# A change to a kernel

A Trainium2 kernel in raw Bass. Each change is traced through the code before it is run; then its result is given, and at the end why.

## The inputs

From the reference program:

~~~python
D_MODEL = 1024
BATCH = 1
SEQ = 512
DEPTH = 2
N_MIXERS = 2
MIX_WIDTH = D_MODEL
X_WIDTH = D_MODEL // 4
N_X_HEADS = 4
X_HEAD_DIM = X_WIDTH // N_X_HEADS
SEQ_MIX_WIDTH = MIX_WIDTH - X_WIDTH
LIN_HEAD_DIM = 128
N_LIN_HEADS = SEQ_MIX_WIDTH // LIN_HEAD_DIM
CONV_WIDTH = 4
CHUNK = 64
SB_HEAD_DIM = 64
N_SB_HEADS = SEQ_MIX_WIDTH // SB_HEAD_DIM
SB_BLOCK = 128
N_MEM = 256
D_FF = 4 * D_MODEL
EPS = 1e-6
N_A_LAYERS = (DEPTH + 1) // 2
N_B_LAYERS = DEPTH // 2
IN_A = 4 * SEQ_MIX_WIDTH + 2 * N_LIN_HEADS + X_WIDTH
IN_B = 3 * SEQ_MIX_WIDTH + X_WIDTH
DEPTH_2 = 1
HG_HEADS = 8
HG_DK = 128
HG_DV = D_MODEL // HG_HEADS
HG_KW = HG_HEADS * HG_DK
HG_VW = HG_HEADS * HG_DV
HG_CHUNK = 32
CONV_WIDTH_2 = D_MODEL
CONV_K = 31
IN_SIZES = (HG_KW, HG_KW, HG_VW, HG_VW, CONV_WIDTH_2, CONV_WIDTH_2, D_MODEL, D_MODEL)
IN_SPLITS = tuple(int(s) for s in np.cumsum(IN_SIZES)[:-1])
N_IN = sum(IN_SIZES)
PEER_HEADS = 8
PEER_NKEYS = 128
PEER_EXPERTS = PEER_NKEYS * PEER_NKEYS
def setup_inputs(seed=0):
    out = dict(first_inputs(seed))
    for name, value in second_inputs(seed + 1).items():
        if name != "x":
            out[name + "_2"] = value
    return out
def setup_inputs(seed=0):
    import zlib
    import numpy as np
    out = dict(_drawn_inputs(seed))
    spreads = {}
    factors = {'mem_norm': 3.521,
     'dt_bias_a': 8.0,
     'ada_b_2': 7.698,
     'norm1_g_2': 8.0,
     'lb_logits_2': 3.765,
     'hg_norm_g_2': 8.0,
     'conv_b_2': 64.0,
     'conv_ln_g_2': 64.0,
     'conv_ln_b_2': 64.0,
     'norm2_g_2': 40.023,
     'final_g_2': 7.812}
    for name, (base, spread) in spreads.items():
        noise = np.random.default_rng([zlib.crc32(name.encode()), seed]).standard_normal(out[name].shape)
        drawn = base * np.exp(spread * noise) if base else spread * noise
        out[name] = jnp.asarray(drawn.astype(out[name].dtype))
    for name, factor in factors.items():
        out[name] = (out[name] * factor).astype(out[name].dtype)
    return out
~~~

## The kernel

This version passes the check below. Parts that the changes do not touch are left out, as marked.

~~~python
from contextlib import ExitStack
import concourse.bass as bass
from concourse import mybir
F32 = mybir.dt.float32
F32R = mybir.dt.float32r
U32 = mybir.dt.uint32
ALU = mybir.AluOpType
ACT = mybir.ActivationFunctionType
AX_X = mybir.AxisListType.X
P = 128
SEQ = 512
D = 1024
DT = D // P
# ... lines 14 to 21 left out
LH = MW // P
# ... lines 23 to 30 left out
HH = 8
# ... lines 32 to 36 left out
RING = 4
# ... lines 38 to 43 left out
class Tile:
    def __init__(self, sem, n, bank, use):
        self.sem, self.n, self.bank, self.use = sem, n, bank, use
# ... lines 47 to 49 left out
        self.slot, self.load, self.before = slot, load, before
        self.then = None
def build(nc, a, out):
    ctx = ExitStack()
    with ctx:
# ... lines 55 to 59 left out
        X = sb("residual", [P, DT, SEQ])
        with nc.sbuf_tensor("split_normed", [P, DT, SEQ], F32R) as split_H:
# ... lines 62 to 65 left out
        with nc.sbuf_tensor("split_arena", [P, ARENA], F32R) as split_arena:
# ... lines 67 to 91 left out
        sqb = sb("squares", [P, 2, SEQ])
        rstd = sb("rstd", [P, 2, SEQ])
        small6 = sb("head_scalars", [LH, 2])
        psum = [ctx.enter_context(nc.psum_tensor(f"bank{i}", [P, 512], F32)) for i in range(8)]
# ... lines 96 to 103 left out
        def region(off, tiles, width=SEQ):
            return arena[:, off:off + tiles * width].rearrange("p (t n) -> p t n", n=width)
        landed = [sem(f"weights_landed{i}") for i in range(RING)]
        half_done = sem("half_unit_done")
        psum_full = sem("psum_full")
        bank_out = [sem(f"bank_read{i}") for i in range(8)]
# ... lines 110 to 119 left out
        def aux(bank):
            count["aux"] += 1
            uses[bank] += 1
            return Tile(psum_full, count["aux"], bank, uses[bank])
# ... lines 124 to 149 left out
        def column_units(w, first, n, ada=False):
            us = []
# ... lines 152 to 159 left out
        norms = [aux(4)]
# ... lines 161 to 176 left out
        def split_units(us):
            for u in us:
                u.split = split_halves[0]
                split_halves[0] += 2
# ... lines 181 to 208 left out
        for g in range(LH // GH):
            d = {"prep": [[aux(4 * (j % 2) + b) for b in range(4)] for j in range(GH)], "X": [], "TX": [], "UX": []}
            for lv in range(LEVELS):
                d["X"].append([aux(2 * j) for j in range(GH)])
# ... lines 213 to 247 left out
        norms.append(aux(4))
# ... lines 249 to 267 left out
        norms.append(aux(4))
# ... lines 269 to 281 left out
        split_units(wide_units)
        ln_mean, ln_var = aux(5), aux(4)
        yb_units, yb_tiles = column_units(a["w_b_2"][0], 0, D // UNIT_N)
        zg_units, zg_tiles = [], []
        hg = []
        for h in range(HH):
            if h % 2 == 0:
                zg_units.append(unit(k_major(w2)[:, :, Z_G + P * h:Z_G + P * (h + 2)]))
            zg_tiles.append(half_tile(zg_units[-1], h % 2, h % 4))
            e = {"diag": aux(6)}
            if h:
                hg[h - 1]["kv"] = aux(6)
            e["lv"] = [aux(4 + lv % 2) for lv in range(LEVELS)]
            if h:
                hg[h - 1]["o"] = aux(7)
            e["kturn"], e["vturn"] = aux(6), aux(7)
            hg.append(e)
        hg[HH - 1]["kv"], hg[HH - 1]["o"] = aux(6), aux(7)
        zga_units, zga_tiles = column_units(w2, Z_GA, D // UNIT_N)
# ... lines 301 to 308 stand in the diff
        for g in range(PH // SG):
            for j in range(SG * g, SG * (g + 1)):
                pq_units.append(unit(wq[:, :, UNIT_N * j:UNIT_N * (j + 1)], slots=2))
                pq_tiles += [half_tile(pq_units[-1], h, (2 * j + h) % 4) for h in range(2)]
            if g == 0:
                tok_turns = [[aux(2 * (n % 2) + i) for i in range(2)] for n in range(TT)]
# ... lines 315 to 323 left out
        norms.append(aux(4))
# ... lines 325 to 350 left out
        def split_region(off, tiles, width=SEQ):
            return split_arena[:, off:off + tiles * width].rearrange("p (t n) -> p t n", n=width)
        mlp_w = [split_arena[:, i * HALVES * 1024:(i + 1) * HALVES * 1024].rearrange("p (s n) -> p s n", n=1024) for i in range(2)]
        M_HID = 2 * HALVES * 1024
        hid_hi, hid_lo = [split_region(M_HID + i * QT * SEQ, QT) for i in range(2)]
        in_hi, in_lo = [split_region(M_HID + (2 * QT + i * DT) * SEQ, DT) for i in range(2)]
# ... lines 357 to 371 left out
        PAD = CONV_B - 1
        glu = arena[:, 0:DT * (SEQ + PAD)].rearrange("p (t n) -> p t n", n=SEQ + PAD)
        yb_f = region(0, DT)
        A2 = DT * (SEQ + PAD)
        hq_f, hk_f, hb_f, hv_f = [region(A2 + i * DT * SEQ, DT) for i in range(4)]
        F2 = A2 + 4 * DT * SEQ
        hs_f = region(F2, 8)
        h_dif, h_pair, h_score = [hs_f[:, 2 * i:2 * i + 2, :] for i in range(3)]
# ... lines 380 to 386 stand in the diff
        pq_f = region(0, HP)
        key_rows = arena[:, F2:F2 + HP * P].rearrange("p (i d) -> p i d", d=P)
        rows = arena[:, HP * SEQ:HP * SEQ + GATHER * D].rearrange("p (s d) -> p s d", d=D)
        keys_t, score_s = ring[:, 2, :], ring[:, 3, :]
        work_a, work_b = [memk[:, i, :, :].rearrange("p t n -> p (t n)") for i in range(2)]
        h_tok = Y[:, :, :].rearrange("p a n -> p (a n)").rearrange("p (t d) -> p t d", d=D)
        y_acc = H[:, :, :].rearrange("p a n -> p (a n)").rearrange("p (t d) -> p t d", d=D)
        tk = sqb[:, :, :].rearrange("p a n -> p (a n)")
# ... lines 395 to 441 left out
        split_ready = sem("weight_split_ready")
        in_high = sem("input_high_ready")
        in_split = sem("input_split_ready")
# ... lines 445 to 447 left out
        mix_ready = sem("mix_ready")
# ... lines 449 to 468 left out
        merged = sem("merged_ready")
# ... lines 470 to 488 left out
        def full(eng, t):
            eng.wait_ge(t.sem, t.n)
        def have(eng, t):
            eng.wait_ge(bank_out[t.bank], t.use)
        def free(pe, t):
            if t.use > 1:
                pe.wait_ge(bank_out[t.bank], t.use - 1)
        pre_mlp = [2, 4]
        class Chain:
            def __init__(self, eng, s):
                self.eng, self.s, self.n = eng, s, 0
# ... lines 500 to 503 left out
            def link(self, ins):
                self.eng.wait_ge(self.s, self.mark(ins))
            def wait(self, n):
                self.eng.wait_ge(self.s, n)
# ... lines 508 to 513 left out
        def f32(ap):
            return ap.bitcast(F32)
        def blk(ap, n):
            return ap[:, n * P:(n + 1) * P]
        def raw(u):
            return ring[:, u.slot, :].rearrange("p (k n) -> p k n", n=UNIT_N)
# ... lines 520 to 539 left out
        def _(sp):
            sp.dma_start(x_rows, a["x"].rearrange("o (t p) d -> p (o t) d", p=P)).then_inc(s_x, 16)
            sp.dma_start(mem_rows, a["mem"].rearrange("o (t p) d -> p (o t) d", p=P)).then_inc(s_mem, 16)
            def load(u):
                if u.before:
                    sp.wait_ge(half_done, 2 * (u.before.u + 1))
                sp.dma_start(ring[:, u.slot, 0:u.src.shape[1] * u.cols].rearrange("p (k n) -> p k n", n=u.cols),
                             u.src).then_inc(landed[u.slot], 16)
            def load_mlp(l):
                up, down = k_major(a["w_up"][l]), k_major(a["w_down"][l])
                with sp.Fori(0, QUARTERS) as i:
                    for j, u in enumerate(mlps[l]["units"]):
                        src = (up[:, :, bass.ds(i * (4 * UNIT_N) + j * UNIT_N, UNIT_N)] if j < 4 else
                               down[:, bass.ds(i * QT, QT), (j - 4) * UNIT_N:(j - 3) * UNIT_N])
                        sp.wait_ge(half_done, i * 16 + 2 * (u.before.u + 1))
                        sp.dma_start(ring[:, u.slot, :].rearrange("p (k n) -> p k n", n=UNIT_N),
                                     src).then_inc(landed[u.slot], 16)
            for u in units[:mlps[0]["first"]]:
                load(u)
            load_mlp(0)
            for u in units[mlps[0]["first"] + 8 * QUARTERS:mlps[1]["first"]]:
                load(u)
# ... lines 562 to 568 stand in the diff
                load(u)
            for n in range(TT):
                have(sp, out_turn[n][0])
                have(sp, out_turn[n][1])
                sp.dma_start(out[0, n * P:(n + 1) * P, :], h_tok[:, n, :]).then_inc(stored, 16)
            sp.wait_ge(stored, 16 * TT)
        @block.gpsimd
        def _(pool):
# ... lines 577 to 581 left out
            def select(t, pattern, op, base, cm, fill):
                return pool.affine_select(out=t, in_=t, pattern=pattern, compare_op=op, fill=fill, base=base,
# ... lines 584 to 595 left out
            ch.link(pool.iota(iota_i[:], [[1, TOPK]], base=0, channel_multiplier=0))
            pool.tensor_copy(iota16[:], iota_i[:]).then_inc(s_const, 1)
            def scale_modulation(layer):
                for u in ada_units:
                    if u.layer == layer:
                        pool.wait_ge(landed[u.slot], 16 * u.load)
# ... lines 602 to 604 left out
            for g, d in enumerate(delta):
                for lv in range(LEVELS):
                    for j in range(GH):
                        if lv == 0:
                            have(pool, d["prep"][j][3])
                        else:
                            full(pool, d["X"][lv - 1][j])
# ... lines 612 to 615 left out
            def split_half(u, h, w, waits, at):
                part = raw(u)[:, :, h * P:(h + 1) * P]
                hi, lo = [x[:, (u.split + h) % w[0].shape[1], :].rearrange("p (k n) -> p k n", n=P) for x in w]
                for s_, v in waits:
                    pool.wait_ge(s_, v)
                pool.tensor_tensor(hi, part, bc_mid(ones[:], DT), ALU.mult).then_inc(split_hi, 1)
                pool.wait_ge(split_hi, at)
                pool.tensor_tensor(lo, part, f32(hi), ALU.subtract).then_inc(split_ready, 1)
            for l in range(DEPTH):
                if l:
                    scale_modulation(l)
                with pool.Fori(0, QUARTERS) as i:
                    for u in mlps[l]["units"]:
                        for h in range(2):
                            split_half(u, h, mlp_w, ((landed[u.slot], i * 32 + 16 * u.load),
                                                     (half_done, i * 16 + 2 * u.u + h + 1 - HALVES)),
                                       i * 16 + u.split + h + 1)
            for u in wide_units:
                for h in range(2):
                    split_half(u, h, wide_w, ((landed[u.slot], 16 * u.load), (half_done, 2 * u.u + h - 1)), u.split + h + 1)
            pool.wait_ge(cum_ready, 1)
            for h in range(HH):
                for lv in range(LEVELS):
# ... lines 639 to 643 left out
                        pool.wait_ge(h_pairs, r - 1 if lv >= 2 else h * LEVELS)
                    mid = b[:, :, half - 1:half].to_broadcast([P, SEQ // (2 * half), half])
                    pool.tensor_tensor(dif[:, :, 0:half], mid, b[:, :, 0:half], ALU.subtract)
                    pool.tensor_tensor(dif[:, :, half:], b[:, :, half:], mid, ALU.subtract).then_inc(h_sub, 1)
                if h:
# ... lines 649 to 654 stand in the diff
                for table in (a["peer_u_2"][0], a["peer_v_2"][0]):
                    if phase % 2 == 0 and n:
                        pool.wait_ge(odd_free, PH + n * NE // 2)
                    with pool.Fori(0, PH // 2) as i:
                        pool.wait_ge(pass_done, i * 9 + (phase * 36 + 1))
                        pool.wait_ge(id_ready, i + (n * (PH // 2) + 1))
                        pool.tensor_tensor(gate_pass[:], zeros[:, 0:1], zeros[:, 0:1], ALU.add).then_inc(pass_done, 1)
                        for half in range(2):
# ... lines 663 to 665 left out
                            for k in range(TOPK):
                                if k % 4 == 0:
# ... lines 668 to 673 left out
                                    pool.tensor_tensor(gate_pass[:], zeros[:, 0:1], zeros[:, 0:1], ALU.add).then_inc(
# ... lines 675 to 680 left out
        def _(pe):
            nrm = [0]
            def norm_sum(t, width=SEQ, sq=None):
                i = nrm[0]
                nrm[0] += 1
                free(pe, t)
                for k in range(DT):
                    pe.wait_ge(sq_ready, DT * i + k + 1)
                    m = pe.matmul(psum[t.bank][:, 0:width], ones[:], sq[:, k, :] if sq is not None else
                                  sqb[:, k % 2, 0:width], start=k == 0, stop=k == DT - 1)
                    if k < DT - 1:
                        m.then_inc(sq_used, 1)
                    else:
                        m.then_inc(psum_full, 1)
            def block_of(u, k, c, n=P):
                return ring[:, u.slot, k * u.cols + c:k * u.cols + c + n]
            def project(us, tiles, rhs, width=SEQ, ready=None):
                for j, u in enumerate(us):
                    pe.wait_ge(landed[u.slot], 16 * u.load)
                    for h in range(2):
                        t = tiles[2 * j + h]
                        free(pe, t)
                        for k in range(DT):
                            if ready and j == 0 and h == 0:
                                ready(k)
                            m = pe.matmul(psum[t.bank][:, 0:width], block_of(u, k, h * P), rhs[:, k, :],
                                          start=k == 0, stop=k == DT - 1)
                        m.then_inc(half_done, 1)
                    modulation(u.then)
            def modulation(u):
# ... lines 711 to 714 left out
                if c == 0:
                    free(pe, t)
                pe.wait_ge(mod_sum, u.ada + 1)
                for h in range(2):
                    pe.matmul(psum[t.bank][:, c + h:c + h + 1], mod_part[:, u.ada % 2, h * P:(h + 1) * P], ones[:, 0:1],
                              start=True, stop=True).then_inc(half_done, 1)
# ... lines 721 to 723 left out
            def turn(t, parts):
                free(pe, t)
# ... lines 726 to 731 left out
            def cross_attention(l):
                c = cross[l]
                q, kk, vv = memq_of[l], memk[:, l], memv[:, l]
                def scores(x):
                    r = slice((x % 2) * XD, (x % 2) * XD + XD)
                    for b in range(2):
                        t = c["sc"][x][b]
                        free(pe, t)
# ... lines 740 to 761 left out
            def head_sums(tiles, base):
                for i, t in enumerate(tiles):
                    free(pe, t)
                    pe.wait_ge(hs_ready, base + i + 1)
                    pe.matmul(psum[t.bank][:], ones[:], sqb[:, i % 2, :], start=True, stop=True).then_inc(psum_full, 1)
            def split_product(u, h, w, t, a_hi, a_lo, ready):
                hi, lo = [x[:, (u.split + h) % w[0].shape[1], :].rearrange("p (k n) -> p k n", n=P) for x in w]
                for k in range(DT):
                    ready(k)
                    pe.matmul(psum[t.bank][:], hi[:, k, :], a_hi[:, k, :], start=k == 0, stop=False)
                    pe.matmul(psum[t.bank][:], lo[:, k, :], a_hi[:, k, :], start=False, stop=False)
                    m = pe.matmul(psum[t.bank][:], hi[:, k, :], a_lo[:, k, :], start=False, stop=k == DT - 1)
                m.then_inc(half_done, 1)
            def mlp(l):
                m = mlps[l]
                with pe.Fori(0, QUARTERS) as i:
                    for j, u in enumerate(m["units"]):
                        up = j < 4
                        a_hi, a_lo = (in_hi, in_lo) if up else (hid_hi, hid_lo)
                        for h in range(2):
                            t = (m["up_tiles"] if up else m["down_tiles"])[2 * (j % 4) + h]
                            pe.wait_ge(split_ready, i * 16 + u.split + h + 1)
                            pe.wait_ge(bank_out[t.bank], i * 4 + (t.use - 1))
                            def ready(k):
                                if j == 0 and h == 0:
                                    pe.wait_ge(in_split, DT * l + k + 1)
# ... lines 788 to 804 left out
            for l in range(DEPTH):
                uk, uv = kv_units[l]
                project([uk], key_tiles[l], mem_n, NMEM, normed if l == 0 else None)
                pe.wait_ge(landed[uv.slot], 16 * uv.load)
                for n in range(2):
# ... lines 810 to 814 left out
                    m.then_inc(half_done, 1)
# ... lines 816 to 819 left out
            pe.wait_ge(landed[head_unit.slot], 16 * head_unit.load)
            for h, t in enumerate(head_tiles):
# ... lines 822 to 825 left out
                m.then_inc(half_done, 1)
# ... lines 827 to 927 left out
            def mixed(l):
                def ready(k):
                    if k < MT:
                        if l == 0:
                            pe.wait_ge(mix_ready, k + 1)
# ... lines 933 to 938 left out
                return ready
            project(out_units[0], out_tiles[0], H, ready=mixed(0))
            norm_sum(post[0], sq=branch_sq)
            norm_sum(mlps[0]["norm"])
            mlp(0)
            norm_sum(norms[2])
            project(sq_units, sq_tiles, H, ready=normed)
            for j, u in enumerate(sv_units):
                pe.wait_ge(landed[u.slot], 16 * u.load)
                for h in range(2):
                    t = sv_tiles[2 * j + h]
                    free(pe, t)
# ... lines 951 to 954 left out
                    m.then_inc(half_done, 1)
                modulation(u.then)
            project(memq_units[1], memq_tiles[1], H)
            pre[0] += 1
            cross_attention(1)
            def stick_scores(h):
                r = slice((h % 2) * SD, (h % 2) * SD + SD)
                for j, t in enumerate(stick[h]["z"]):
                    free(pe, t)
# ... lines 964 to 968 left out
            for h in range(SH):
# ... lines 970 to 972 left out
                for j, t in enumerate(stick[h]["sum"]):
                    pe.wait_ge(soft_ready, TT * (h + 1))
                    free(pe, t)
# ... lines 976 to 980 left out
                free(pe, t)
# ... lines 982 to 987 left out
            project(out_units[1], out_tiles[1], H, ready=mixed(1))
            norm_sum(post[1], sq=branch_sq)
            norm_sum(mlps[1]["norm"])
            mlp(1)
            norm_sum(norms[3])
            for j, (u, h) in enumerate((u, h) for u in wide_units for h in range(2)):
                t = (glu_tiles + zf_tiles + zq_tiles + zi_tiles + zgb_tiles)[j]
                pe.wait_ge(split_ready, u.split + h + 1)
                free(pe, t)
                split_product(u, h, wide_w, t, split_H, wide_lo,
                              lambda k: pe.wait_ge(in_split, DEPTH * DT + k + 1) if j == 0 else None)
            free(pe, ln_mean)
# ... lines 1000 to 1003 left out
            norm_sum(ln_var)
            project(yb_units, yb_tiles, Y, ready=lambda k: pe.wait_ge(ln_out, k + 1))
            def hgrn_kv(h):
                t = hg[h]["kv"]
                free(pe, t)
                have(pe, hg[h]["kturn"])
                have(pe, hg[h]["vturn"])
# ... lines 1011 to 1013 left out
            def hgrn_out(h):
                t = hg[h]["o"]
                free(pe, t)
                pe.wait_ge(h_qd, h + 1)
                have(pe, hg[h]["kv"])
                have(pe, hg[h]["lv"][LEVELS - 1])
                for n in range(TT):
                    if n:
                        pe.matmul(blk(psum[t.bank], n), blk(h_state, n - 1), blk(hq_f[:, h, :], n), start=True, stop=False)
                    m = pe.matmul(blk(psum[t.bank], n), blk(hv_f[:, h, :], n), blk(h_score[:, h % 2, :], n), start=n == 0,
                                  stop=True)
                m.then_inc(psum_full, 1)
            for t in zq_tiles + zi_tiles:
                have(pe, t)
# ... lines 1028 to 1039 stand in the diff
                    m = pe.matmul(blk(psum[t.bank], n), blk(hk_f[:, h, :], n), blk(hq_f[:, h, :], n), start=True, stop=True)
                m.then_inc(psum_full, 1)
# ... lines 1042 to 1047 stand in the diff
                    for n in range(TT):
# ... lines 1049 to 1054 stand in the diff
                turn(hg[h]["kturn"], [blk(h_kdec, n) for n in range(TT)])
                turn(hg[h]["vturn"], [blk(hv_f[:, h, :], n) for n in range(TT)])
            hgrn_kv(HH - 1)
            hgrn_out(HH - 1)
# ... lines 1059 to 1070 stand in the diff
                for x in pq_tiles[4 * i:4 * i + 4]:
                    have(pe, x)
                for j in range(4):
                    m = pe.matmul(blk(psum[t.bank], j), blk(pq_f[:, 4 * i + j, :], n), blk(keys_t, 4 * i + j), start=True,
                                  stop=True)
                m.then_inc(psum_full, 1)
            for t in key_turn:
                have(pe, t)
            for g in range(PH // SG):
                project(pq_units[SG * g:SG * (g + 1)], pq_tiles[2 * SG * g:2 * SG * (g + 1)], H, ready=normed if g == 0 else None)
# ... lines 1081 to 1089 left out
            for n in range(TT):
                for t in row_sums[n]:
                    free(pe, t)
# ... lines 1093 to 1111 left out
            norm_sum(norms[5])
# ... lines 1113 to 1119 left out
        def _(act):
# ... lines 1121 to 1128 left out
            def norm_scale(t, src, ready, width=SEQ, scale=1.0 / D, sq=None):
                i = nrm[0]
                nrm[0] += 1
                for k in range(DT):
                    ready(act, k)
                    if k >= 2 and sq is None:
                        act.wait_ge(sq_used, (DT - 1) * i + k - 1)
                    act.activation(sqb[:, k % 2, 0:width] if sq is None else sq[:, k, :], src[:, k, :],
                                   ACT.Square).then_inc(sq_ready, 1)
                full(act, t)
                act.activation(rstd[:, 0, 0:width], psum[t.bank][:, 0:width], ACT.Ln, bias=eps[:, 0:1],
                               scale=scale).then_inc(bank_out[t.bank], 1)
                have(act, t)
                act.activation(rstd[:, 0, 0:width], rstd[:, 0, 0:width], ACT.Exp, scale=-0.5).then_inc(rstd_ready, 1)
            def head_scale(tiles, base, src, scale, ready=None, tail=None):
                def finish(i):
                    t = tiles[i]
                    full(act, t)
                    if i >= 2:
                        act.wait_ge(hn_out, base + i - 1)
# ... lines 1149 to 1152 left out
                for i in range(len(tiles)):
                    if ready:
                        ready(i)
                    act.activation(sqb[:, i % 2, :], src[:, i, :], ACT.Square).then_inc(hs_ready, 1)
                    if i:
                        finish(i - 1)
                finish(len(tiles) - 1)
            def take(t, dst, func=ACT.Copy, width=SEQ, rows=slice(0, P)):
# ... lines 1161 to 1175 left out
            def branch_out(tiles, t):
                def ready(eng, k):
# ... lines 1178 to 1180 left out
            def mlp(l):
                m = mlps[l]
                for k in range(DT):
                    act.wait_ge(norm_out, DT * pre_mlp[l] + k + 1)
                    act.activation(in_hi[:, k, :], H[:, k, :], ACT.Copy).then_inc(in_high, 1)
                with act.Fori(0, QUARTERS) as i:
                    for j, t in enumerate(m["up_tiles"]):
                        act.wait_ge(up_ready, i * QT + (FT * l + j + 1))
                        act.wait_ge(t.sem, i * 16 + t.n)
                        act.activation(sqb[:, j % 2, :], psum[t.bank][:], ACT.Relu).then_inc(bank_out[t.bank], 1)
                        act.wait_ge(bank_out[t.bank], i * 4 + t.use)
                        act.activation(sqb[:, j % 2, :], sqb[:, j % 2, :], ACT.Square).then_inc(relu_ready, 1)
                def added(eng, k):
                    t = m["down_tiles"][k]
                    eng.wait_ge(bank_out[t.bank], t.use + 4 * (QUARTERS - 1))
                norm_scale(m["post"], Y, added, sq=branch_sq)
            upd = [0]
            def residual(eng, k):
                eng.wait_ge(x_ready, DT * (upd[0] - 1) + k + 1)
# ... lines 1200 to 1257 left out
            for n, st in enumerate(scan):
                for g in range(2):
                    t = st["o"][g]
                    full(act, t)
                    act.activation(q_f[:, g * GH:(g + 1) * GH, n * P:(n + 1) * P], psum[t.bank][:, 0:GH * P].rearrange(
                        "p (h c) -> p h c", c=P), ACT.Copy).then_inc(bank_out[t.bank], 1)
# ... lines 1264 to 1270 left out
            for i, t in enumerate(sq_tiles):
                full(act, t)
                dst, s = (sq_f[:, i, :], SD ** -0.5) if i < MT else (sk_f[:, i - MT, :], 1.0)
                act.activation(dst, psum[t.bank][:], ACT.Copy, scale=s).then_inc(bank_out[t.bank], 1)
            for i, t in enumerate(sv_tiles):
                full(act, t)
                j, h = divmod(i, 2)
                act.activation(sv_tok[:, 2 * h:2 * h + 2, j * UNIT_N:(j + 1) * UNIT_N],
                               psum[t.bank][:].rearrange("p (t w) -> p t w", w=UNIT_N), ACT.Copy).then_inc(bank_out[t.bank], 1)
# ... lines 1280 to 1311 left out
            norm_scale(mlps[1]["norm"], X, residual)
# ... lines 1313 to 1317 left out
            norm_scale(norms[3], X, residual)
            for k in range(DT):
                act.wait_ge(norm_out, DT * (DEPTH * 2 + 1) + k + 1)
                act.activation(split_H[:, k, :], sqb[:, k % 2, :], ACT.Copy).then_inc(in_high, 1)
            for j in range(DT // 2):
                for h in range(2):
# ... lines 1324 to 1327 left out
                    act.activation(sqb[:, h, :], psum[t.bank][:], ACT.Sigmoid).then_inc(bank_out[t.bank], 1)
            for k, t in enumerate(zf_tiles):
                take(t, hb_f[:, k, :], ACT.Sigmoid)
            for k, t in enumerate(zq_tiles):
                take(t, hq_f[:, k, :])
# ... lines 1333 to 1335 left out
            for k, t in enumerate(zgb_tiles):
                take(t, yb_f[:, k, :], ACT.Sigmoid)
            full(act, ln_mean)
            act.activation(rstd[:, 1, :], psum[ln_mean.bank][:], ACT.Copy, scale=1.0 / D).then_inc(bank_out[ln_mean.bank], 1)
            log_exp_table()
            norm_scale(ln_var, Y, lambda eng, k: eng.wait_ge(centered, k + 1))
# ... lines 1342 to 1351 left out
            for h in range(HH):
                e = hg[h]
# ... lines 1354 to 1356 left out
                if h:
                    take(hg[h - 1]["o"], hq_f[:, h - 1, :])
                act.wait_ge(h_sub, (h + 1) * (LEVELS + 1))
                act.activation(h_kdec, h_kdec, ACT.Exp)
                if h:
                    have(act, hg[h - 1]["kv"])
                act.activation(h_eb, hb_f[:, h, :], ACT.Exp).then_inc(h_tail, 1)
                if h:
                    full(act, hg[h - 1]["kv"])
                take(e["kturn"], h_kdt)
                take(e["vturn"], hv_f[:, h, :])
                take(zg_tiles[h], Y[:, h, :])
            take(hg[HH - 1]["o"], hq_f[:, HH - 1, :])
            for t in zg_tiles:
                have(act, t)
            act.activation(Y[:, :, :], Y[:, :, :], ACT.Silu).then_inc(gate2_ready, 1)
            for k, t in enumerate(zga_tiles):
# ... lines 1374 to 1382 stand in the diff
                if g == 0:
                    for n in range(TT):
                        for i in range(2):
                            take(tok_turns[n][i], h_tok[:, n, 512 * i:512 * (i + 1)])
                take(peer_scores[0][g], score_s[:, 512 * g:512 * (g + 1)])
            for n in range(TT + 1):
# ... lines 1389 to 1401 left out
            norm_scale(norms[5], X, lambda eng, k: eng.wait_ge(x_ready, 4 * DT + 1))
# ... lines 1403 to 1405 left out
        def _(dve):
# ... lines 1407 to 1418 left out
            def add_branch(gain):
# ... lines 1420 to 1422 left out
                for k in range(DT + 1):
# ... lines 1424 to 1426 left out
                    if k:
                        ch.wait(marks[k - 1])
                        dve.tensor_tensor(X[:, k - 1, :], X[:, k - 1, :], Y[:, k - 1, :], ALU.add).then_inc(x_ready, 1)
            def sum_modulation(u):
                dve.wait_ge(mod_scaled, u.ada + 1)
                if u.ada >= 2:
                    dve.wait_ge(half_done, 2 * (ada_units[u.ada - 2].u + 1))
                dve.tensor_reduce(mod_part[:, u.ada % 2, :], raw(u).rearrange("p k n -> p n k"), AX_X,
                                  ALU.add).then_inc(mod_sum, 1)
            def keep_modulation(layer):
                t = ada_tiles[layer]
                full(dve, t)
                dve.tensor_tensor(ada[:].rearrange("p a k -> p (a k)")[:, t.first:t.end], psum[t.bank][:, 0:t.end - t.first],
                                  vec[:, voff["ada_b_2"] + t.first:voff["ada_b_2"] + t.end], ALU.add).then_inc(
                    bank_out[t.bank], 1)
            def mlp(l):
                m = mlps[l]
                for k in range(DT):
                    dve.wait_ge(in_high, DT * l + k + 1)
                    dve.tensor_tensor(in_lo[:, k, :], H[:, k, :], f32(in_hi[:, k, :]), ALU.subtract).then_inc(in_split, 1)
# ... lines 1447 to 1449 left out
                with dve.Fori(0, QUARTERS) as i:
                    for j in range(QT):
                        dve.wait_ge(relu_ready, i * QT + (FT * l + j + 1))
                        dve.tensor_copy(hid_hi[:, j, :], sqb[:, j % 2, :]).then_inc(hid_high, 1)
                        dve.wait_ge(hid_high, i * QT + (FT * l + j + 1))
                        dve.tensor_tensor(hid_lo[:, j, :], sqb[:, j % 2, :], f32(hid_hi[:, j, :]),
                                          ALU.subtract).then_inc(up_ready, 1)
                    for k, t in enumerate(m["down_tiles"]):
                        dve.wait_ge(t.sem, i * 16 + t.n)
                        dve.tensor_tensor(Y[:, k, :], Y[:, k, :], psum[t.bank][:], ALU.add).then_inc(bank_out[t.bank], 1)
# ... lines 1460 to 1538 left out
            for g, d in enumerate(delta):
                heads = range(g * GH, (g + 1) * GH)
                for j, h in enumerate(heads):
# ... lines 1542 to 1549 left out
                    dve.tensor_tensor(kdec_tok[:, h, :], psum[gb.bank][:, P - 1::P], gc_tok[:, :, h],
                                      ALU.subtract).then_inc(bank_out[gb.bank], 1)
# ... lines 1552 to 1563 left out
                for j in range(GH):
                    dve.wait_ge(lvl_ready, (g * LEVELS) * GH + j + 1)
                    dve.tensor_tensor(chunks(U_t[j]), eye, chunks(B_t[j]), ALU.subtract).then_inc(unit_ready, 1)
                    t = d["X"][0][j]
                    full(dve, t)
                    dve.tensor_tensor(chunks(T_t[j]), eye, chunks(psum[t.bank]), ALU.subtract).then_inc(bank_out[t.bank], 1)
                for lv in range(1, LEVELS):
                    for j in range(GH):
                        if lv < LEVELS - 1:
                            t = d["TX"][lv][j]
                            full(dve, d["UX"][lv][j])
                            dve.tensor_tensor(T_t[j], T_t[j], psum[t.bank][:], ALU.subtract).then_inc(bank_out[t.bank], 1)
                        t = d["UX"][lv][j]
                        full(dve, t)
                        dve.tensor_tensor(U_t[j], U_t[j], psum[t.bank][:], ALU.subtract).then_inc(bank_out[t.bank], 1)
# ... lines 1579 to 1590 left out
            for n, st in enumerate(scan):
                for g in range(2):
                    if n:
# ... lines 1594 to 1596 left out
                        dve.tensor_tensor(v, v, psum[t.bank][:, 0:GH * P].rearrange("p (h e) -> p h e", e=P),
                                          ALU.subtract).then_inc(bank_out[t.bank], 1)
# ... lines 1599 to 1610 left out
            for h in range(LH):
# ... lines 1612 to 1615 left out
                dve.tensor_tensor(H[:, h, :], q_f[:, h, :], gate_f[:, h, :], ALU.mult).then_inc(mix_ready, 1)
# ... lines 1617 to 1626 left out
            def softplus(h):
                for j, t in enumerate(stick[h]["z"]):
# ... lines 1629 to 1632 left out
                    dve.scalar_tensor_tensor(dst, psum[t.bank][:, j * P:], 0.0, stick_tmp[:, j, j * P:], ALU.max,
                                             ALU.add).then_inc(bank_out[t.bank], 1)
# ... lines 1635 to 1655 left out
            dve.tensor_tensor(lb[:, 0, :], vec[:, l0:l0 + DT], lb[:, 0, :], ALU.subtract).then_inc(lb_exp, 1)
# ... lines 1657 to 1660 left out
            def modulate(i):
# ... lines 1662 to 1664 left out
                for k in range(DT + 1):
# ... lines 1666 to 1668 left out
                    if k:
                        ch.wait(marks[k - 1])
                        dve.tensor_scalar(H[:, k - 1, :], H[:, k - 1, :], ada[:, 3 * i, k - 1:k], None,
                                          ALU.add).then_inc(norm_out, 1)
            nrm[0] += 1
            dve.wait_ge(rstd_ready, nrm[0])
            for k in range(DT + 1):
                if k < DT:
                    if k >= 2:
                        dve.wait_ge(in_split, DEPTH * DT + k - 1)
                    m = ch.mark(dve.scalar_tensor_tensor(sqb[:, k % 2, :], X[:, k, :], mod_gain[:, 0, k:k + 1], rstd[:, 0, :],
                                                         ALU.mult, ALU.mult))
                if k:
                    dve.wait_ge(in_high, DEPTH * DT + k)
                    dve.tensor_tensor(wide_lo[:, k - 1, :], sqb[:, (k - 1) % 2, :], f32(split_H[:, k - 1, :]),
                                      ALU.subtract).then_inc(in_split, 1)
                if k < DT:
                    ch.wait(m)
                    dve.tensor_scalar(sqb[:, k % 2, :], sqb[:, k % 2, :], ada[:, 0, k:k + 1], None, ALU.add).then_inc(norm_out, 1)
# ... lines 1688 to 1693 left out
            for j in range(DT // 2):
                for h in range(2):
# ... lines 1696 to 1698 left out
                    dve.tensor_tensor(glu[:, 2 * j + h, PAD:], psum[t.bank][:], sqb[:, h, :], ALU.mult).then_inc(
                        bank_out[t.bank], 1)
            for k in range(0, DT, 2):
                for kk in (k, k + 1):
                    have(dve, glu_tiles[4 * (kk // 2) + kk % 2])
                m2 = [ch.mark(dve.tensor_scalar(Y[:, kk, :], glu[:, kk, 0:SEQ], vcol("conv_w_2", kk), vcol("conv_b_2", kk),
                                                ALU.mult, ALU.add)) for kk in (k, k + 1)]
                for j in range(1, CONV_B):
                    for s_, kk in enumerate((k, k + 1)):
                        ch.wait(m2[s_])
                        m = dve.scalar_tensor_tensor(Y[:, kk, :], glu[:, kk, j:j + SEQ], vcol("conv_w_2", j * DT + kk),
                                                     Y[:, kk, :], ALU.mult, ALU.add)
# ... lines 1711 to 1715 left out
            for k in range(DT):
                dve.tensor_tensor(H[:, k, :], f32(split_H[:, k, :]), f32(wide_lo[:, k, :]), ALU.add).then_inc(in_joined, 1)
            dve.wait_ge(in_joined, DT)
            fm = []
            for k, t in enumerate(zf_tiles):
                have(dve, t)
                dve.tensor_scalar(hb_f[:, k, :], hb_f[:, k, :], lb[:, 1, k:k + 1], lb[:, 0, k:k + 1], ALU.mult,
                                  ALU.add).then_inc(forget_ready, 1)
            for k in range(DT):
                dve.wait_ge(forget_ready, k + 1)
                fm.append(ch.mark(dve.tensor_scalar(hk_f[:, k, :], hb_f[:, k, :], -1.0, 1.0, ALU.mult, ALU.add)))
            have(dve, ln_mean)
            for k in range(DT):
                dve.tensor_tensor(Y[:, k, :], Y[:, k, :], rstd[:, 1, :], ALU.subtract).then_inc(centered, 1)
# ... lines 1730 to 1737 left out
            for lv in range(LEVELS + 1):
# ... lines 1739 to 1743 left out
                ch.link(dve.tensor_tensor(dst[:, :, h:], src[:, :, h:], src[:, :, 0:P - h], ALU.add))
                src, dst = dst, src
            dve.wait_ge(cum_ready, 1)
            for k, t in enumerate(yb_tiles):
                full(dve, t)
                have(dve, zgb_tiles[k])
                dve.tensor_tensor(yb_f[:, k, :], psum[t.bank][:], yb_f[:, k, :], ALU.mult).then_inc(bank_out[t.bank], 1)
            def chunk_states(h):
                t = hg[h]["kv"]
                full(dve, t)
                if h:
                    full(dve, hg[h - 1]["o"])
                ch.link(dve.tensor_copy(blk(h_state, 0), blk(psum[t.bank], 0)))
                for n in range(1, TT - 1):
                    m = dve.scalar_tensor_tensor(blk(h_state, n), blk(h_state, n - 1), h_eb[:, n * P + P - 1:n * P + P],
                                                 blk(psum[t.bank], n), ALU.mult, ALU.add)
# ... lines 1760 to 1763 left out
            for h in range(HH):
                e = hg[h]
# ... lines 1766 to 1768 left out
                if h >= 2:
                    full(dve, hg[h - 2]["o"])
                dve.tensor_tensor(chunks(score), chunks(psum[t.bank]), bc_mid(ident[:], TT), ALU.mult).then_inc(
                    bank_out[t.bank], 1)
                def pairs(lv):
# ... lines 1774 to 1777 left out
                    elif h:
                        full(dve, hg[h - 1]["lv"][LEVELS - 2 + lv])
                    dve.wait_ge(h_exp, r + 1)
                    v = [x.rearrange("p (n w) -> p n w", w=2 * half) for x in
                         (h_pair[:, lv % 2, :], h_dif[:, lv % 2, :], hk_f[:, h, :], hq_f[:, h, :])]
# ... lines 1783 to 1791 left out
                    full(dve, tl)
                    have(dve, e["lv"][lv - 1] if lv else e["diag"])
                    dve.copy_predicated(chunks(score), bc_mid(level_mask[:, lv, :].bitcast(U32), TT),
                                        chunks(psum[tl.bank])).then_inc(bank_out[tl.bank], 1)
                dve.wait_ge(h_tail, h + 1)
                dve.tensor_tensor(h_kdec, h_kdec, hk_f[:, h, :], ALU.mult).then_inc(h_kd, 1)
# ... lines 1798 to 1815 stand in the diff
                                         ALU.add).then_inc(bank_out[t.bank], 1)
            modulate(1)
            s3 = score_s.rearrange("p (i c) -> p i c", c=P)
            left_keys = work_a.rearrange("p (i c) -> p i c", c=P)
            left_sums = work_a.rearrange("p (h c) -> p h c", c=TOPK * TOPK)
            sums = work_b
            def best16(groups, val, idx, src, left):
                for lo in (0, 8):
                    cur = src if lo == 0 else left
                    for i in range(groups):
                        ch.mark(dve.max(val[:, i, lo:lo + 8], cur[:, i, :]))
                    m = ch.n
                    for i in range(groups):
                        ch.wait(m - groups + 1 + i)
                        ch.mark(dve.max_index(idx[:, i, lo:lo + 8], val[:, i, lo:lo + 8], cur[:, i, :]))
                        if lo == 0:
                            ch.mark(dve.match_replace(left[:, i, :], val[:, i, lo:lo + 8], cur[:, i, :], -3.0e38))
                    ch.wait(ch.n)
            def search(n, g):
# ... lines 1835 to 1842 left out
                ch.link(dve.tensor_tensor(sums.rearrange("p (h x y) -> p h x y", x=TOPK, y=TOPK),
                                          pair[:, :, 0, :].unsqueeze(3).to_broadcast(grid),
                                          pair[:, :, 1, :].unsqueeze(2).to_broadcast(grid), ALU.add))
# ... lines 1846 to 1850 left out
                for side, dst in ((0, e_first), (1, e_second)):
# ... lines 1852 to 1856 left out
                    ch.link(dve.tensor_reduce(dst[:, es], hit, AX_X, ALU.add))
                ch.link(dve.scalar_tensor_tensor(e_first[:, es], e_first[:, es], float(NKEY), e_second[:, es], ALU.mult,
                                                 ALU.add))
                dve.tensor_copy(experts[n % 2][:, es], e_first[:, es]).then_inc(id_ready, 1)
                dve.tensor_tensor(gates[n % 2][:, es].rearrange("p (h k) -> p h k", k=TOPK), best[:, heads, :],
                                  best[:, heads, 0:1].to_broadcast([P, SG, TOPK]), ALU.subtract).then_inc(soft_in, 1)
# ... lines 1863 to 1867 left out
            def row_dots(n, first, count):
                phase = 2 * n
                with dve.Fori(0, count) as i:
                    dve.wait_ge(dots_taken, i + (n * PH + first + 1))
                    for k in range(TOPK):
                        dve.wait_ge(row_landed[k], i * 16 + 16 * (phase * PH + first + 1))
                        dve.tensor_tensor_reduce(rows[:, k, :], rows[:, k, :], h_tok[:, n, :], 1.0, 0.0, ALU.mult, ALU.add,
# ... lines 1875 to 1879 left out
            for n in range(TT):
# ... lines 1881 to 1892 left out
                ch.link(dve.tensor_reduce(gate_sum[:, 0, :], g3, AX_X, ALU.add))
# ... lines 1894 to 1902 left out
                for g in range(PH // SG):
                    with dve.Fori(0, SG) as i:
# ... lines 1905 to 1913 left out
                        for k in range(0, TOPK, 2):
                            dve.wait_ge(row_free, i * TOPK + (at + k - 2))
                            dve.wait_ge(row_landed[k], i * 16 + 16 * (phase * PH + g * SG + 1))
                            part = y_acc[:, k // 2 % 2, :]
                            dve.scalar_tensor_tensor(part, rows[:, k, :], row_w[:, k:k + 1], part, ALU.mult, ALU.add).then_inc(
# ... lines 1919 to 1956 left out
~~~

## The check

Each version is built for the chip and then run in the instruction-level simulator with its race detector on. The run must end, and the outputs must be finite and agree with the reference within bounds. A version can fail by a data race, a semaphore race, a deadlock, NaN or inf, wrong values, a read of memory that it has not written, or a refusal by the build. The simulator fills memory that was never written with NaN and refuses most reads of bytes that still belong to an earlier tile. The race detector takes semaphore waits and drains, with what follows from them, as order. Queue order serves between TensorE's matmuls and transposes, except in the row-tile case below; on another engine it does not order a compute instruction's write after an earlier compute instruction's read, whatever the distance. It also counts as data races, when nothing orders them, two engines on one PSUM bank and 32-partition quadrant, reads included; two matmuls from different row tiles of one tiling mode into one bank and quadrant; and two Pool instructions in which different Q7 cores both read or both write the same 16 partitions, the cores being counted from each operand's start partition. A wait on an engine's compute instruction covers its earlier compute instructions. Most reads of SBUF or PSUM bytes last written under another tensor's name are refused, padding included.

## Change 1, to the kernel above

~~~diff
--- before.py
+++ after.py
@@ -301,8 +301,9 @@
         hg_sums = [aux(4 + h % 4) for h in range(HH)]
         ya_units, ya_tiles = column_units(a["w_a_2"][0], 0, D // UNIT_N)
         wo_units, wo_tiles = column_units(a["w_out_2"][0], 0, D // UNIT_N)
+        split_units(ya_units + wo_units)
+        norms.append(aux(4))
         key_turn = [aux(4 + i) for i in range(HP // 4)]
-        norms.append(aux(4))
         SG = 2
         pq_units, pq_tiles, tok_turns, peer_scores = [], [], [], [[]]
         wq = k_major(a["peer_wq_2"][0])
@@ -380,7 +381,8 @@
         h_kdec, h_eb = hs_f[:, 6, :], hs_f[:, 7, :]
         h_kdt, h_state = rstd[:, 0, :], rstd[:, 1, :]
         zga_f = hb_f
-        merged_f = hk_f
+        mixed_lo = split_region(A2 + 3 * DT * SEQ, DT)
+        merged_hi, merged_lo = split_region(A2, DT), split_region(A2 + DT * SEQ, DT)
         wide_lo = split_region(A2 + DT * SEQ, DT)
         wide_w = [split_arena[:, F2 + i * 2048:F2 + (i + 1) * 2048].rearrange("p (s n) -> p s n", n=1024) for i in range(2)]
         mod_gain = sb("modulated_gain", [P, 2, DT])
@@ -562,7 +564,7 @@
             load_mlp(1)
             for u in units[mlps[1]["first"] + 8 * QUARTERS:pq_units[0].u]:
                 load(u)
-            for t in ya_tiles:
+            for t in wo_tiles:
                 have(sp, t)
             sp.dma_start(key_rows, a["peer_keys_2"].rearrange("o h s n d -> n (o h s) d")).then_inc(s_keys, 16)
             for u in pq_units:
@@ -649,6 +651,12 @@
                     full(pool, hg[h - 1]["kturn"])
                 pool.tensor_tensor(chunks(h_kdec), chunks(hb_f[:, h, :])[:, :, P - 1:P].to_broadcast([P, TT, P]),
                                    chunks(hb_f[:, h, :]), ALU.subtract).then_inc(h_sub, 1)
+            for i, u in enumerate(ya_units + wo_units):
+                for h in range(2):
+                    t = hg[HH - 1]["o"]
+                    split_half(u, h, wide_w, ((landed[u.slot], 16 * u.load),
+                                              (bank_out[t.bank], t.use) if i == 0 else (half_done, 2 * u.u + h - 1)),
+                               u.split + h + 1)
             pool.memset(gate_pass[:], 0.0).then_inc(pass_done, 1)
             phase = 0
             for n in range(TT):
@@ -1028,12 +1036,14 @@
             pe.wait_ge(in_joined, DT)
             pe.wait_ge(cum_ready, 1)
             for h in range(HH):
-                u, t = zg_units[h // 2], zg_tiles[h]
-                pe.wait_ge(landed[u.slot], 16 * u.load)
-                free(pe, t)
-                for k in range(DT):
+                def gate(k):
+                    u, t = zg_units[h // 2], zg_tiles[h]
+                    if k == 0:
+                        pe.wait_ge(landed[u.slot], 16 * u.load)
+                        free(pe, t)
                     m = pe.matmul(psum[t.bank][:], block_of(u, k, (h % 2) * P), H[:, k, :], start=k == 0, stop=k == DT - 1)
-                m.then_inc(half_done, 1)
+                    if k == DT - 1:
+                        m.then_inc(half_done, 1)
                 t = hg[h]["diag"]
                 free(pe, t)
                 for n in range(TT):
@@ -1042,6 +1052,7 @@
                 if h:
                     hgrn_kv(h - 1)
                 for lv in range(LEVELS):
+                    gate(lv)
                     t = hg[h]["lv"][lv]
                     free(pe, t)
                     pe.wait_ge(h_pairs, h * LEVELS + lv + 1)
@@ -1049,6 +1060,7 @@
                         p = blk(h_pair[:, lv % 2, :], n)
                         m = pe.matmul(blk(psum[t.bank], n), p, p, start=True, stop=True)
                     m.then_inc(psum_full, 1)
+                gate(DT - 1)
                 if h:
                     hgrn_out(h - 1)
                 pe.wait_ge(h_kd, h + 1)
@@ -1059,12 +1071,17 @@
             project(zga_units, zga_tiles, H)
             pre[0] += 1
             head_sums(hg_sums, 3 * LH)
-            project(ya_units, ya_tiles, hq_f, ready=lambda k: pe.wait_ge(mix_ready, LH + k + 1))
-            project(wo_units, wo_tiles, merged_f, ready=lambda k: pe.wait_ge(merged, k + 1))
+            for us, tiles, hi, lo, base in ((ya_units, ya_tiles, split_H, mixed_lo, 3 * DT),
+                                            (wo_units, wo_tiles, merged_hi, merged_lo, 4 * DT)):
+                for j, t in enumerate(tiles):
+                    u, h = us[j // 2], j % 2
+                    pe.wait_ge(split_ready, u.split + h + 1)
+                    free(pe, t)
+                    split_product(u, h, wide_w, t, hi, lo, lambda k: pe.wait_ge(in_split, base + k + 1) if j == 0 else None)
+            norm_sum(norms[4])
             pe.wait_ge(s_keys, 16)
             for i, t in enumerate(key_turn):
                 turn(t, [key_rows[:, 4 * i + j, :] for j in range(4)])
-            norm_sum(norms[4])
             def key_scores(n, i):
                 t = peer_scores[n][i]
                 free(pe, t)
@@ -1374,9 +1391,15 @@
                 take(t, zga_f[:, k, :], ACT.Sigmoid)
             log_exp_table()
             head_scale(hg_sums, 3 * LH, hq_f, 1.0 / P, lambda i: have(act, hg[i]["o"]))
+            for h in range(HH):
+                act.wait_ge(mix_ready, LH + h + 1)
+                act.activation(split_H[:, h, :], hq_f[:, h, :], ACT.Copy).then_inc(in_high, 1)
+            for k in range(DT):
+                act.wait_ge(merged, k + 1)
+                act.activation(merged_hi[:, k, :], sqb[:, k % 2, :], ACT.Copy).then_inc(in_high, 1)
+            norm_scale(norms[4], X, lambda eng, k: have(eng, wo_tiles[k]))
             for i, t in enumerate(key_turn):
                 take(t, keys_t[:, 512 * i:512 * (i + 1)])
-            norm_scale(norms[4], X, lambda eng, k: have(eng, wo_tiles[k]))
             for g in range(PH // SG):
                 for i in range(2 * SG * g, 2 * SG * (g + 1)):
                     take(pq_tiles[i], pq_f[:, i, :])
@@ -1798,18 +1821,34 @@
                 dve.tensor_tensor(hq_f[:, h, :], hq_f[:, h, :], h_eb, ALU.mult).then_inc(h_qd, 1)
             chunk_states(HH - 1)
             dve.wait_ge(gate2_ready, 1)
+            def mixed_rest(h):
+                dve.wait_ge(in_high, 3 * DT + h + 1)
+                dve.tensor_tensor(mixed_lo[:, h, :], hq_f[:, h, :], f32(split_H[:, h, :]), ALU.subtract).then_inc(in_split, 1)
             for h in range(HH):
                 dve.wait_ge(hr_ready, 3 * LH + h + 1)
                 dve.scalar_tensor_tensor(hq_f[:, h, :], hq_f[:, h, :], vcol("hg_norm_g_2", h), rstd[:, h % 2, :], ALU.mult,
                                          ALU.mult).then_inc(hn_out, 1)
                 dve.wait_ge(hn_out, 3 * LH + h + 1)
                 dve.tensor_tensor(hq_f[:, h, :], hq_f[:, h, :], Y[:, h, :], ALU.mult).then_inc(mix_ready, 1)
+                if h:
+                    mixed_rest(h - 1)
+            mixed_rest(HH - 1)
+            def merged_rest(k):
+                dve.wait_ge(in_high, 4 * DT + k + 1)
+                dve.tensor_tensor(merged_lo[:, k, :], sqb[:, k % 2, :], f32(merged_hi[:, k, :]), ALU.subtract).then_inc(
+                    in_split, 1)
             for k, t in enumerate(ya_tiles):
                 full(dve, t)
                 have(dve, zga_tiles[k])
-                dve.tensor_tensor(merged_f[:, k, :], psum[t.bank][:], zga_f[:, k, :], ALU.mult).then_inc(bank_out[t.bank], 1)
+                if k >= 2:
+                    dve.wait_ge(in_split, 4 * DT + k - 1)
+                part = sqb[:, k % 2, :]
+                dve.tensor_tensor(part, psum[t.bank][:], zga_f[:, k, :], ALU.mult).then_inc(bank_out[t.bank], 1)
                 have(dve, t)
-                dve.tensor_tensor(merged_f[:, k, :], merged_f[:, k, :], yb_f[:, k, :], ALU.add).then_inc(merged, 1)
+                dve.tensor_tensor(part, part, yb_f[:, k, :], ALU.add).then_inc(merged, 1)
+                if k:
+                    merged_rest(k - 1)
+            merged_rest(DT - 1)
             for k, t in enumerate(wo_tiles):
                 full(dve, t)
                 dve.scalar_tensor_tensor(X[:, k, :], psum[t.bank][:], ada[:, 2, k:k + 1], X[:, k, :], ALU.mult,
~~~

### Trace

**Step 1. The diff in order.**
- Build lists: `split_units(ya_units + wo_units)` numbers 8 more units. `norms[4]` (bank 4) takes its `psum_full` count before `key_turn`.
- Layout: `merged_f` is gone. `mixed_lo` lies at A2+3·4096 (hv_f's bytes), `merged_hi` at A2 (hq_f), and `merged_lo` at A2+4096 (hk_f).
- SP: the `key_rows` DMA waits for `wo_tiles` instead of `ya_tiles`.
- Pool: 16 `split_half` calls into `wide_w`, touching `split_hi` and `split_ready`.
- PE: the zg matmuls become `gate(k)`, interleaved with the level products. ya and wo use `split_product`. `norm_sum(norms[4])` comes before the key turns.
- ACT: 8 copies into `split_H`, 8 into `merged_hi`, each with `in_high` +1. `norm_scale(norms[4])` moves ahead of the key takes.
- DVE: `mixed_rest` inside the head loop, `merged_rest` inside the merge loop, and merge parts held in `sqb[k % 2]`.

**Step 2. Counts.** Do `in_high` and `in_split` start at 3·DT = 24? The two mlps give 8 each, with DVE waiting on `DT * l + k + 1`. The wide stage gives 8, with DVE waiting on `DEPTH * DT + k`. That makes 24, so mixed values run 25..32 and merged values 33..40. PE bases `3 * DT` and `4 * DT` match.

**Step 3. Aux order.** PE runs hg_sums, then `norm_sum(norms[4])`, then the turns, which matches the new allocation order. On bank 4, `key_turn[0]` waits for the Ln evacuation of `norms[4]`, and ACT performs them in that same order. This is consistent.

**Step 4. `gate(k)`.** Are all eight k issued? The loop supplies 0..LEVELS-1, then 7. The constant is left out. The score chunk is 128 wide and `diag` covers only the identity, so halves 1 to 64 need 7 levels, giving k = 0..7. The zg group stays open in bank h%4 while the other products use banks 4 to 7, so no `start=True` clears its bits: the Trainium skill's PSUM page limits that clearing to the bank written. `half_done` still rises once per head, in unit order. ACT takes `zg_tiles[h]` after the turns of h, which follow `gate(7)`, so no cycle arises here.

**Step 5. Pool's `wide_w` writes.** They cover F2..F2+4096, meaning h_dif, h_pair, h_score, h_kdec and h_eb. Could a reader be live? The first unit waits for ACT's evacuation of the last `o`. That follows PE's `o` matmuls, which wait on `have(pe, hg[h]["kv"])` and `h_qd`. DVE's last h_eb read and PE's last h_pair, h_score and h_kdec reads come before. Later halves wait `half_done` ≥ 2u+h-1, which is the product two halves back and the previous user of the same w slot. Both writes and raw reads end before PE passes `split_ready`, so ring reuse follows too.

**Step 6. `key_rows`.** It overlaps `wide_w[0]`. All wo evacuations are awaited, and each follows its PE product, so PE has finished reading. Weight loads before the pq units are issued earlier on SP, so this wait holds back none of them.

**Step 7. ACT and DVE through the head loop.** Does `mixed_rest` placed inside the loop wait on something that needs the loop to advance? DVE, for each h:
- waits `hr_ready` ≥ 3·LH+h+1;
- scales, `then_inc(hn_out, 1)`, bringing it to 3·LH+h+1;
- multiplies, `mix_ready` +1;
- `if h: mixed_rest(h - 1)`, which begins `dve.wait_ge(in_high, 3 * DT + h + 1)` with its argument h-1.

ACT runs the whole of `head_scale(hg_sums, 3 * LH, ...)` first. Only after it comes `for h in range(HH): act.wait_ge(mix_ready, LH + h + 1)` with the copies that raise `in_high`. Inside `head_scale`, `finish(i)` has `if i >= 2: act.wait_ge(hn_out, base + i - 1)`, because rstd has two slots.

By hand, with base = 3·LH:
- ACT finish(0), finish(1): no `hn_out` wait.
- DVE h=0: `hn_out` = base+1, with no rest.
- DVE h=1: `hn_out` = base+2, `mix_ready` = LH+2, then `mixed_rest(0)` waits `in_high` ≥ 25. The value is 24.
- ACT finish(2) needs base+1 and passes. Finish(3) needs base+2 and passes.
- ACT finish(4) needs base+3. That increment is DVE's scale for h=2, which stands behind `mixed_rest(0)` on DVE's queue.

ACT's copy for h=0, the only source of the 25th `in_high`, stands behind finish(4) to finish(7). So DVE waits for ACT and ACT for DVE.

**Step 8. Can anything break the cycle?** Another source of `in_high`: the printed increments before this point are exactly the 24 of step 2, and the DVE bases agree. Another source of `hn_out`: the base convention counts one per head, and DVE cannot reach h=2. The four lines left out of `finish` stand beside the printed wait and cannot remove it. The `head_scale` call passes no `tail`, so no copy is slipped in between heads. Nothing closes the suspicion: every schedule reaches this state.

**Step 9. The remaining places.** In the merge loop, `merged_rest(k - 1)` waits for ACT copy k-1, which needs only `merged` ≥ k, already issued, so that loop makes no cycle. Reuse of `sqb[k % 2]` at k ≥ 2 waits `in_split` ≥ 4·DT+k-1, the rest of k-2, which itself follows ACT's read. `merged_hi[0]` over hq_f follows `merged` ≥ 1, after `mixed_rest(7)` and all eight ACT reads. `norm_scale(norms[4])` writes sqb after `have(wo_tiles[0])`, which follows `merged_rest(7)`. `split_H` is rewritten after ACT has taken every zga tile, so PE's H reads are over. The new `split_arena` views are fully written under that name before being read.

**Step 10. Forecast.** Counts, banks and overwrites hold in the printed lines. The one fault is the cycle in step 7, certain on every schedule: DVE stops in `mixed_rest(0)` for `in_high` 25 while ACT stops in `finish(4)` for `hn_out` base+3. No output is produced. The version is expected to deadlock.

Verdict before the run: it deadlocks (chance of passing: 2 in 100).

### Result

The version deadlocked.

~~~text
DeadlockException: Deadlock detected!
simulate(): machine quiescent with 26 timeline(s) still parked — deadlock:
  core 0 I-12051: parked on SemWait { wait: SyncWait { sync_type: semaphore, id: 132, ant_name: Some("head_norm_ready"), wait_mode: sem_ge_imm, wait_value: Some(21), wait_reg: None }, receive_overhead_ns: 8 }
  core 0 I-1407: parked on SemWait { wait: SyncWait { sync_type: semaphore, id: 104, ant_name: Some("half_unit_done"), wait_mode: sem_ge_imm, wait_value: Some(321), wait_reg: None }, receive_overhead_ns: 35 }
  core 0 I-15031: parked on SemWait { wait: SyncWait { sync_type: semaphore, id: 148, ant_name: Some("input_high_ready"), wait_mode: sem_ge_imm, wait_value: Some(25), wait_reg: None }, receive_overhead_ns: 7 }
[cut]
~~~

## Trying a fix

Step 7 found this. ACT's line in the message is `head_norm_ready` at 21, which is 3·LH+3 with LH = 6; DVE's is `input_high_ready` at 25, in `mixed_rest(0)`. The residues must follow all eight head scalings, since ACT's copies follow the whole `head_scale`.

~~~diff
--- before.py
+++ after.py
@@ -1831,7 +1831,6 @@
                 dve.wait_ge(hn_out, 3 * LH + h + 1)
                 dve.tensor_tensor(hq_f[:, h, :], hq_f[:, h, :], Y[:, h, :], ALU.mult).then_inc(mix_ready, 1)
-                if h:
-                    mixed_rest(h - 1)
-            mixed_rest(HH - 1)
+            for h in range(HH):
+                mixed_rest(h)
             def merged_rest(k):
                 dve.wait_ge(in_high, 4 * DT + k + 1)
~~~

DVE now issues all eight `hn_out` and `mix_ready` increments before its first wait on `in_high`, so ACT finishes `head_scale` and makes its copies. The counts stay at 25 to 32, and every residue is still formed before the merge overwrites `hq_f`. The new risk is only what the deadlock hid: the ring, `wide_w` and `sqb` reuse in the split products, and the left-out value of LEVELS on which the eight `gate` calls rest. The printed waits appear to cover them. Chance of passing: 84 in 100.

The patched version passed the check.

The run confirms that the cycle is gone and that nothing behind it fails; the patched version was not run on a chip. The patch cures the fault and gives up only the interleaving of subtractions with scalings. "The residues must follow all eight head scalings" is too strong: `finish(7)` waits for base+6, so six suffice. The name of `hn_out` and LEVELS rest on left-out lines.

## Why change 1 failed

The rule is from the code: each engine runs its own program in order, so a wait may not stand before an increment that its own producer still needs before it can make the awaited one. Before the change, DVE's head loop waited only on `hr_ready` and its own `hn_out`, so each scale freed an rstd slot for ACT. The Trainium skill's page on debugging hangs names an unsatisfiable set of semaphore waits as a cause of hangs, so a chip would hang too (not run).

The trace in hindsight. The forecast was right. Step 7 decided it, and its values recount: 24 against 25 on `in_high`, and base+3 against base+2 on `hn_out`. Step 4 inferred seven levels, and step 9 ordered the reads of H before the `split_H` rewrite, both with defining lines left out. The run settles the deadlock. The patched version keeps the splits, banks and buffers that steps 3 to 6 and 9 cleared, and it passed in the simulator.

To carry over. When a wait on another engine's output is added inside a loop that also feeds that engine, check whether the producer reaches its increment only after work that needs more of this loop's trips than come before the new wait.
